# A change to a kernel

A Trainium2 kernel in Tile. Each change is traced through the code before it is run; then its result is given, and at the end why.

## The inputs

From the reference program:

~~~python
D_MODEL = 1024
BATCH = 1
SEQ = 1024
DEPTH = 1
MIX_WIDTH = D_MODEL
DIFF_WIDTH = MIX_WIDTH // 2
RET_WIDTH = MIX_WIDTH - DIFF_WIDTH
N_DIFF_HEADS = 4
DIFF_HEAD_DIM = DIFF_WIDTH // N_DIFF_HEADS // 2
DIFF_V_DIM = 2 * DIFF_HEAD_DIM
N_RET_HEADS = 4
RET_HEAD_DIM = RET_WIDTH // N_RET_HEADS
D_FF = 4 * D_MODEL
Q_BLOCK = 128
RET_CHUNK = 128
NORM_EPS = 1e-5
IN_WIDTH = 3 * DIFF_WIDTH + 4 * RET_WIDTH
kernel_name = "hybrid_diffattn_retention_block"
_first_inputs = setup_inputs
_narrow_inputs = setup_inputs
_drawn_inputs = setup_inputs
def setup_inputs(seed: int = 0) -> dict:
    key = jax.random.key(seed)
    ks = jax.random.split(key, 16)
    f32 = jnp.float32
    def nrm(k, shape, scale):
        return jax.random.normal(k, shape, f32) * scale
    return {
        "x": nrm(ks[0], (BATCH, SEQ, D_MODEL), 1.0),
        "norm1_g": 1.0 + nrm(ks[1], (DEPTH, D_MODEL), 0.02),
        "w_in": nrm(ks[2], (DEPTH, D_MODEL, IN_WIDTH), D_MODEL ** -0.5),
        "lambda_q1": nrm(ks[3], (DEPTH, DIFF_HEAD_DIM), 0.1),
        "lambda_k1": nrm(ks[4], (DEPTH, DIFF_HEAD_DIM), 0.1),
        "lambda_q2": nrm(ks[5], (DEPTH, DIFF_HEAD_DIM), 0.1),
        "lambda_k2": nrm(ks[6], (DEPTH, DIFF_HEAD_DIM), 0.1),
        "diff_norm_g": 1.0 + nrm(ks[7], (DEPTH, DIFF_V_DIM), 0.02),
        "ret_norm_g": 1.0 + nrm(ks[8], (DEPTH, RET_WIDTH), 0.02),
        "w_out": nrm(ks[9], (DEPTH, MIX_WIDTH, D_MODEL), MIX_WIDTH ** -0.5),
        "norm2_g": 1.0 + nrm(ks[10], (DEPTH, D_MODEL), 0.02),
        "w_up": nrm(ks[11], (DEPTH, D_MODEL, D_FF), D_MODEL ** -0.5),
        "w_down": nrm(ks[12], (DEPTH, D_FF, D_MODEL), D_FF ** -0.5),
        "final_norm_g": 1.0 + nrm(ks[13], (D_MODEL,), 0.02),
    }
def setup_inputs(seed=0):
    import zlib
    import numpy as np
    out = dict(_first_inputs(seed))
    spreads = {}
    factors = {'lambda_q1': 4.024,
     'lambda_k1': 2.917,
     'lambda_q2': 8.0,
     'diff_norm_g': 5.299,
     'ret_norm_g': 7.959,
     'norm2_g': 3.582,
     'final_norm_g': 2.733}
    for name, (base, spread) in spreads.items():
        noise = np.random.default_rng([zlib.crc32(name.encode()), seed]).standard_normal(out[name].shape)
        drawn = base * np.exp(spread * noise) if base else spread * noise
        out[name] = __import__('jax').numpy.asarray(drawn.astype(out[name].dtype))
    for name, factor in factors.items():
        out[name] = (out[name] * factor).astype(out[name].dtype)
    return out
def setup_inputs(seed=0):
    out = dict(_narrow_inputs(seed))
    wider = {'lambda_q2': 12.0, 'diff_norm_g': 3.99, 'ret_norm_g': 4.05, 'final_norm_g': 3.07}
    for name, times in wider.items():
        mean = out[name].mean()
        out[name] = (mean + times * (out[name] - mean)).astype(out[name].dtype)
    return out
def setup_inputs(seed=0):
    import zlib
    import numpy as np
    out = dict(_drawn_inputs(seed))
    spreads = {}
    factors = {'lambda_q2': 8.0}
    for name, (base, spread) in spreads.items():
        noise = np.random.default_rng([zlib.crc32(name.encode()), seed]).standard_normal(out[name].shape)
        drawn = base * np.exp(spread * noise) if base else spread * noise
        out[name] = __import__('jax').numpy.asarray(drawn.astype(out[name].dtype))
    for name, factor in factors.items():
        out[name] = (out[name] * factor).astype(out[name].dtype)
    return out
~~~

## The kernel

This version passes the check below.

~~~python
import math
from contextlib import ExitStack
import numpy as np
import concourse.bass as bass
import concourse.tile as tile
from concourse import mybir
from concourse._compat import with_exitstack
F32 = mybir.dt.float32
F32R = mybir.dt.float32r
AF = mybir.ActivationFunctionType
ALU = mybir.AluOpType
P = 128
S = 1024
D = 1024
NB = S // P
KC = D // P
DFF = 4096
NFU = DFF // P
NH = 4
EPS = 1e-5
LAMBDA_INIT = 0.8 - 0.6 * math.exp(-0.3 * 0)
MASKED = -1.0e30
WARM = 10
SLOTS = {"x": 16, "raw": 5, "pair": 12, "m": 5, "p": 4, "tab": 2}
@with_exitstack
def hybrid_block_kernel(
    ctx: ExitStack,
    tc: tile.TileContext,
    xT: bass.AP,
    x: bass.AP,
    w_in: bass.AP,
    w_out: bass.AP,
    w_up: bass.AP,
    w_down: bass.AP,
    gains: bass.AP,
    gf: bass.AP,
    lam_vecs: bass.AP,
    consts: bass.AP,
    decay: bass.AP,
    out: bass.AP,
):
    nc = tc.nc
    PSUM = bass.MemoryType.PSUM
    const = ctx.enter_context(tc.tile_pool(name="const", bufs=1))
    small = ctx.enter_context(tc.tile_pool(name="small", bufs=3))
    wst = ctx.enter_context(tc.tile_pool(name="wst", bufs=1))
    big = ctx.enter_context(tc.tile_pool(name="big", bufs=1))
    psU = ctx.enter_context(tc.tile_pool(name="psU", bufs=2, space=PSUM))
    psS = ctx.enter_context(tc.tile_pool(name="psS", bufs=2, space=PSUM))
    psT = ctx.enter_context(tc.tile_pool(name="psT", bufs=2, space=PSUM))
    def f(t):
        return t.bitcast(F32)
    def slot(tag, name, shape=(P, 1024), dt=F32):
        return big.tile(list(shape), dt, tag=tag, name=name, bufs=SLOTS[tag])
    def tiny(name, n=1):
        return small.tile([P, n], F32, name=name, tag=f"t{n}", bufs=12 if n < 4 else 6)
    def bank(name):
        return psU.tile([P, 512], F32, tag="u", name=name)
    def banks(name):
        return psS.tile([P, S], F32, tag="s", name=name)
    def tbank(name):
        return psT.tile([P, 512], F32, tag="t", name=name)
    def half(i):
        return slice(i * 512, i * 512 + 512)
    def blk(i):
        return slice(i * P, i * P + P)
    def split(hi, lo, src, lo_eng=None):
        nc.scalar.activation(hi, src, AF.Copy)
        (lo_eng or nc.vector).tensor_tensor(lo, src, f(hi), op=ALU.subtract)
    def weight_tiles(name, pool=None):
        raw = wst.tile([P, 1024], F32, tag="wraw", name=f"{name}_raw", bufs=2)
        if pool is None:
            hi = wst.tile([P, 1024], F32R, tag="whi", name=f"{name}_hi", bufs=2)
            lo = wst.tile([P, 1024], F32R, tag="wlo", name=f"{name}_lo", bufs=2)
        else:
            hi, lo = (slot(pool[i], f"{name}_{i}", dt=F32R) for i in range(2))
        return raw, hi, lo
    def weight(src, name, pool=None):
        raw, hi, lo = weight_tiles(name, pool)
        dst = raw if len(src.shape) == 2 else raw.rearrange("p (a b) -> p a b", a=src.shape[1])
        nc.sync.dma_start(dst, src)
        split(hi, lo, raw, nc.gpsimd)
        return hi, lo
    def rsqrt_mean(dst, ssum, n, tmp):
        nc.vector.tensor_scalar(tmp, ssum, 1.0 / n, EPS, op0=ALU.mult, op1=ALU.add)
        nc.gpsimd.tensor_tensor(dst, tmp, nhalf[:, : dst.shape[-1]], op=ALU.pow)
    gains_sb = const.tile([P, 24], F32, name="gains_sb")
    nc.sync.dma_start(gains_sb, gains)
    g1 = gains_sb[:, 0:8]
    dng = const.tile([P, 1], F32, name="dng")
    nc.vector.tensor_scalar(dng, gains_sb[:, 8:9], 1.0 - LAMBDA_INIT, None, op0=ALU.mult)
    rng = gains_sb[:, 9:13]
    g2c = gains_sb[:, 13:21]
    ident = const.tile([P, P], F32, name="ident")
    maskM = const.tile([P, P], F32, name="maskM")
    ones = const.tile([P, P], F32, name="ones")
    nc.gpsimd.memset(ones, 1.0)
    nhalf = const.tile([P, NB], F32, name="nhalf")
    nc.gpsimd.memset(nhalf, -0.5)
    warm = tbank("warm")
    for i in range(WARM):
        nc.tensor.matmul(warm[:, blk(0)], ones, ones, start=True, stop=True)
    xg_hi = [slot("x", f"xg_hi{c}", dt=F32R) for c in range(KC)]
    xg_lo = [slot("x", f"xg_lo{c}", dt=F32R) for c in range(KC)]
    x_raw = [slot("pair", f"xTraw{c}") for c in range(KC)]
    w_units = {u: weight_tiles(f"w_in{u}") for u in (0, 4)}
    def load_x(c, lo_=0, n=S):
        cs = slice(lo_, lo_ + n)
        raw, hi, lo = x_raw[c][:, cs], xg_hi[c][:, cs], xg_lo[c][:, cs]
        nc.sync.dma_start(raw, xT[blk(c), cs])
        nc.scalar.activation(hi, raw, AF.Copy, scale=g1[:, c : c + 1])
        nc.vector.scalar_tensor_tensor(
            lo, raw, g1[:, c : c + 1], f(hi), op0=ALU.mult, op1=ALU.subtract
        )
    def load_w(u, i):
        ws_ = slice(i * 256, i * 256 + 256)
        raw, hi, lo = (t[:, ws_] for t in w_units[u])
        nc.sync.dma_start(raw, w_in[u, :, ws_])
        split(hi, lo, raw, nc.gpsimd)
    load_w(0, 0)
    load_x(0, 0, 512)
    load_w(4, 0)
    load_x(0, 512, 512)
    load_x(1)
    for i in range(1, 4):
        load_w(0, i)
        load_w(4, i)
        load_x(2 * i)
        load_x(2 * i + 1)
    w_units = {u: w_units[u][1:] for u in w_units}
    nc.sync.dma_start(ident, consts[:, 1152:1280])
    ss1 = const.tile([P, NB], F32, name="ss1")
    rstd1 = const.tile([P, NB], F32, name="rstd1")
    rstdB = slot("tab", "rstdB")
    for hf in range(2):
        for b in range(hf * 4, hf * 4 + 4):
            xb = slot("pair", f"xb{b}")
            nc.sync.dma_start(xb, x[blk(b), :])
            nc.scalar.activation(xb, xb, AF.Square, accum_out=ss1[:, b : b + 1])
        if hf == 0:
            w_units[8] = weight(w_in[8], "w_in8", ("p", "p"))
        ts = slice(hf * 4, hf * 4 + 4)
        rsqrt_mean(rstd1[:, ts], ss1[:, ts], D, tiny("ms", 4))
        diag = slot("pair", f"diag{hf}", (P, 4, P))
        for i in range(4):
            b = hf * 4 + i
            nc.vector.tensor_scalar(diag[:, i, :], ident, rstd1[:, b : b + 1], None, op0=ALU.mult)
        pb = tbank(f"rstdB_ps{hf}")
        nc.tensor.matmul(pb, ones, diag.rearrange("p a b -> p (a b)"), start=True, stop=True)
        nc.scalar.activation(rstdB[:, half(hf)], pb, AF.Copy)
    tabD = slot("tab", "tabD")
    nc.sync.dma_start(tabD, consts[:, 0:1024])
    nc.sync.dma_start(maskM, consts[:, 1024:1152])
    lv = slot("p", "lv", (P, 4, 64))
    nc.sync.dma_start(lv, lam_vecs.partition_broadcast(P))
    ld = const.tile([P, 2], F32, name="ld")
    lj = slot("p", "lj", (P, 64))
    for i in range(2):
        nc.vector.tensor_tensor_reduce(
            lj, lv[:, 2 * i, :], lv[:, 2 * i + 1, :], 1.0, 0.0, ALU.mult, ALU.add, ld[:, i : i + 1]
        )
    le = const.tile([P, 2], F32, name="le")
    nc.scalar.activation(le, ld, AF.Exp)
    neglam = const.tile([P, 1], F32, name="neglam")
    nc.vector.tensor_tensor(neglam, le[:, 1:2], le[:, 0:1], op=ALU.subtract)
    nc.vector.tensor_scalar(neglam, neglam, -LAMBDA_INIT, None, op0=ALU.add)
    def proj_matmuls(ps, w, hf, c):
        whi, wlo = w
        for a, r, first, last in (
            (whi, xg_hi, c == 0, False),
            (whi, xg_lo, False, False),
            (wlo, xg_hi, False, c == KC - 1),
        ):
            nc.tensor.matmul(ps, a[:, blk(c)], r[c][:, half(hf)], start=first, stop=last)
    def evacuate(dst, ps, tab, scale):
        if scale is None:
            nc.vector.tensor_tensor(dst, ps, tab, op=ALU.mult)
        else:
            nc.vector.scalar_tensor_tensor(dst, ps, scale, tab, op0=ALU.mult, op1=ALU.mult)
    def unit(u, dst, key, row=None, scale=None):
        w = weight(w_in[u], f"w_in{u}")
        t = slot("raw", f"proj{u}")
        tab = rstdB
        if row is not None:
            tab = t
            nc.sync.dma_start(t, decay[row : row + 1, :].partition_broadcast(P))
            nc.vector.tensor_tensor(t, t, rstdB, op=ALU.mult)
        for hf in range(2):
            ps = bank(f"pj{u}_{hf}")
            for c in range(KC):
                proj_matmuls(ps, w, hf, c)
                if c % 2 and c < KC - 1:
                    yield
            evacuate(t[:, half(hf)], ps, tab[:, half(hf)], scale)
            if hf == 1:
                dst[key] = t
            yield
    def q_scale(h):
        return 2.0 ** (8.0 * (h + 1) / NH) / 8.0
    raws = [dict() for _ in range(2 * NH)]
    def projections():
        for h in range(1, NH):
            yield from unit(h, raws[h], "q", scale=q_scale(h))
            yield from unit(4 + h, raws[h], "k")
            yield from unit(8 + h, raws[h], "v")
        for h in range(NH):
            d = raws[NH + h]
            yield from unit(16 + h, d, "k", row=4 + h)
            yield from unit(12 + h, d, "q", row=h)
            yield from unit(20 + h, d, "v")
            yield from unit(24 + h, d, "g")
    def pair(src, name):
        hi, lo = slot("pair", f"{name}_hi", dt=F32R), slot("pair", f"{name}_lo", dt=F32R)
        split(hi, lo, src)
        return hi, lo
    def to_tokens(src, hi_of, lo_of, name):
        for g in range(2):
            pt = tbank(f"{name}_tr{g}")
            for i in range(4):
                nc.tensor.transpose(pt[:, blk(i)], src[:, blk(g * 4 + i)], ident)
            p4 = pt.rearrange("p (a b) -> p a b", a=4)
            nc.scalar.activation(hi_of(g), p4, AF.Copy)
            nc.vector.tensor_tensor(lo_of(g), p4, f(hi_of(g)), op=ALU.subtract)
    def values(src, name):
        vs = [slot("pair", f"{name}_{g}", (P, 4, 2, P), F32R) for g in range(2)]
        to_tokens(src, lambda g: vs[g][:, :, 0, :], lambda g: vs[g][:, :, 1, :], name)
        return lambda j: vs[j // 4][:, j % 4, :, :].rearrange("p a b -> p (a b)")
    def attention(h, mix):
        slope = 2.0 ** (-8.0 * (h + 1) / NH)
        d = raws[h]
        lower, upper = slice(0, 64), slice(64, 128)
        qt, kt = d.pop("q"), d.pop("k")
        qs = [slot("pair", f"q{h}_{m}", dt=F32R) for m in range(2)]
        ks = [slot("pair", f"k{h}_{m}", dt=F32R) for m in range(2)]
        klo = slot("pair", f"klo{h}", dt=F32R)
        for m, (own, other) in enumerate(((lower, upper), (upper, lower))):
            nc.scalar.activation(qs[m][own, :], qt[own, :], AF.Copy)
            nc.vector.tensor_tensor(
                qs[m][other, :], qt[own, :], f(qs[m][own, :]), op=ALU.subtract
            )
            nc.scalar.activation(ks[m][own, :], kt[own, :], AF.Copy)
            nc.vector.tensor_copy(ks[m][other, :], f(ks[m][own, :]))
            nc.vector.tensor_tensor(klo[own, :], kt[own, :], f(ks[m][own, :]), op=ALU.subtract)
        v = values(d.pop("v"), f"v{h}")
        o = slot("m", f"ao{h}", (P, NB, P))
        ss = tiny("ass", NB)
        rstd = tiny("arstd", NB)
        def scores(t):
            L = (t + 1) * P
            mx, sm = tiny("mx", 2), tiny("sm", 2)
            pm = []
            pss = [banks(f"sc{h}_{t}_{m}") for m in range(2)]
            for lo_ in range(0, L, 512):
                hs = slice(lo_, min(L, lo_ + 512))
                for m in range(2):
                    nc.tensor.matmul(
                        pss[m][:, hs], qs[m][:, blk(t)], ks[m][:, hs], start=True, stop=False
                    )
                for m, ms in enumerate((lower, upper)):
                    nc.tensor.matmul(
                        pss[m][:, hs], qs[m][ms, blk(t)], klo[ms, hs], start=False, stop=True
                    )
            for m in range(2):
                ps = pss[m]
                sb = slot("p", f"p{h}_{t}_{m}")
                nc.vector.tensor_tensor_reduce(
                    sb[:, :L], ps[:, :L], tabD[:, S - L : S], 1.0, -3.0e38,
                    ALU.add, ALU.max, mx[:, m : m + 1],
                )
                nm = tiny("nm")
                nc.vector.tensor_scalar(nm, mx[:, m : m + 1], -slope, None, op0=ALU.mult)
                nc.scalar.activation(
                    sb[:, :L], sb[:, :L], AF.Exp, bias=nm, scale=slope, accum_out=sm[:, m : m + 1]
                )
                pm.append(sb)
            rs = tiny("rs", 2)
            nc.vector.reciprocal(rs, sm)
            cc = tiny("cc")
            nc.vector.tensor_scalar(
                cc, rs[:, 1:2], sm[:, 0:1], neglam, op0=ALU.mult, op1=ALU.mult
            )
            nc.vector.scalar_tensor_tensor(
                pm[0][:, :L], pm[1][:, :L], cc, pm[0][:, :L], op0=ALU.mult, op1=ALU.add
            )
            return pm[0], rs
        def to_keys(t, A):
            parts = []
            for g0 in range(0, t + 1, 4):
                n = min(4, t + 1 - g0)
                pt = tbank(f"at{h}_{t}_{g0}")
                for i in range(n):
                    nc.tensor.transpose(pt[:, blk(i)], A[:, blk(g0 + i)], ident)
                a2 = slot("pair", f"a{h}_{t}_{g0}", (P, 2, 512), F32R)
                ahi, alo = a2[:, 0, : n * P], a2[:, 1, : n * P]
                nc.scalar.activation(ahi, pt[:, : n * P], AF.Copy)
                nc.vector.tensor_tensor(alo, pt[:, : n * P], f(ahi), op=ALU.subtract)
                parts += [(ahi[:, blk(i)], alo[:, blk(i)]) for i in range(n)]
            return parts
        def weighted(t, parts, rs):
            po = tbank(f"av{h}_{t}")
            for j, (ahi, alo) in enumerate(parts):
                nc.tensor.matmul(po[:, :256], ahi, v(j), start=(j == 0), stop=False)
                nc.tensor.matmul(po[:, :256], alo, v(j), start=False, stop=(j == t))
            o1 = small.tile([P, P], F32, name="o1", tag="o", bufs=2)
            nc.scalar.activation(o1, po[:, P:256], AF.Copy, scale=rs[:, 0:1])
            nc.vector.scalar_tensor_tensor(
                o[:, t, :], po[:, 0:P], rs[:, 0:1], o1, op0=ALU.mult, op1=ALU.add
            )
            oj = small.tile([P, P], F32, name="oj", tag="oj", bufs=1)
            nc.scalar.activation(oj, o[:, t, :], AF.Square, accum_out=ss[:, t : t + 1])
        def finish(g):
            gs = slice(g * 4, g * 4 + 4)
            rsqrt_mean(rstd[:, gs], ss[:, gs], P, tiny("ams", 4))
            pt = tbank(f"amt{h}_{g}")
            for i in range(4):
                t = g * 4 + i
                nc.scalar.activation(o[:, t, :], o[:, t, :], AF.Copy, scale=rstd[:, t : t + 1])
                nc.tensor.transpose(pt[:, blk(i)], o[:, t, :], ident)
            nc.scalar.activation(mix[:, half(g)], pt, AF.Copy, scale=dng)
        yield 3
        ahead = scores(0)
        yield 2
        for n in range(len(late)):
            late.pop(0)()
        for t in range(NB):
            A, rs = ahead
            if t + 1 < NB:
                ahead = scores(t + 1)
            parts = to_keys(t, A)
            yield 1.4
            weighted(t, parts, rs)
            if t == 5:
                finish(0)
            yield 1.2
        late.append(lambda: finish(1))
    def retention(h, mix):
        d = raws[NH + h]
        kt = d.pop("k")
        khi, klo = pair(kt, f"k_r{h}")
        qt = d.pop("q")
        qs = [slot("pair", f"q_r{h}_{g}", (P, 4, 2, P), F32R) for g in range(2)]
        for g in range(2):
            q4 = qt[:, half(g)].rearrange("p (a b) -> p a b", a=4)
            split(qs[g][:, :, 0, :], qs[g][:, :, 1, :], q4)
        kd = [slot("pair", f"kd{h}_{i}", (P, NB, P), F32R) for i in range(2)]
        to_tokens(
            kt,
            lambda g: kd[0][:, g * 4 : g * 4 + 4, :],
            lambda g: kd[1][:, g * 4 : g * 4 + 4, :],
            f"kd{h}",
        )
        yield 1.5
        v = values(d.pop("v"), f"v_r{h}")
        yield 2
        gt = d.pop("g")
        sg = slot("tab", f"sg{h}")
        nc.scalar.activation(sg, gt, AF.Sigmoid)
        nc.vector.tensor_tensor(gt, gt, sg, op=ALU.mult)
        o = slot("m", f"ro{h}", (P, NB, P))
        ss = tiny("rss", NB)
        rstd = tiny("rrstd", NB)
        pst = banks(f"state{h}")
        def steps():
            st = None
            step = 0
            for g in range(2):
                ps = banks(f"rs{h}_{g}")
                for i in range(4):
                    c = g * 4 + i
                    q2 = qs[g][:, i, :, :].rearrange("p a b -> p (a b)")
                    o2 = i * 256
                    nc.tensor.matmul(
                        ps[:, o2 : o2 + 256], khi[:, blk(c)], q2, start=(i % 2 == 0), stop=False,
                        skip_group_check=True,
                    )
                    nc.tensor.matmul(
                        ps[:, o2 : o2 + P], klo[:, blk(c)], q2[:, :P], start=False, stop=True,
                        skip_group_check=True,
                    )
                p4 = ps.rearrange("p (a t b) -> p a t b", a=4, t=2)
                w = slot("tab", f"rw{h}_{g}", (P, 4, P))
                nc.scalar.activation(w, p4[:, :, 1, :], AF.Copy)
                nc.vector.tensor_tensor(w, p4[:, :, 0, :], w, op=ALU.add)
                nc.vector.tensor_tensor(
                    w, w, maskM.unsqueeze(1).to_broadcast([P, 4, P]), op=ALU.mult
                )
                a2 = slot("pair", f"ra{h}_{g}", (P, 2, 512), F32R)
                ahi, alo = a2[:, 0, :], a2[:, 1, :]
                split(ahi, alo, w.rearrange("p a b -> p (a b)"))
                yield step
                step += 1
                for i in range(4):
                    c = g * 4 + i
                    po = tbank(f"rp{h}_{c}")[:, :256]
                    if c:
                        for a in range(2):
                            nc.tensor.matmul(po, qs[g][:, i, a, :], st, start=(a == 0), stop=False)
                    nc.tensor.matmul(po, ahi[:, blk(i)], v(c), start=(c == 0), stop=False)
                    nc.tensor.matmul(po, alo[:, blk(i)], v(c), start=False, stop=True)
                    if c < NB - 1:
                        for a in range(2):
                            nc.tensor.matmul(
                                pst[:, :256], kd[a][:, c, :], v(c),
                                start=(c == 0 and a == 0), stop=(a == 1), skip_group_check=True,
                            )
                        s1 = small.tile([P, P], F32, name="s1", tag="s1", bufs=1)
                        nc.scalar.activation(s1, pst[:, P:256], AF.Copy)
                        nc.vector.tensor_tensor(s1, pst[:, :P], s1, op=ALU.add)
                        st = small.tile([P, 256], F32R, name="st", bufs=2, tag="st")
                        split(st[:, :P], st[:, P:], s1)
                    o1 = small.tile([P, P], F32, name="o1", tag="o", bufs=2)
                    nc.scalar.activation(o1, po[:, P:256], AF.Copy)
                    nc.vector.tensor_tensor(o[:, c, :], po[:, 0:P], o1, op=ALU.add)
                    oj = small.tile([P, P], F32, name="oj", tag="oj", bufs=1)
                    nc.scalar.activation(oj, o[:, c, :], AF.Square, accum_out=ss[:, c : c + 1])
                    yield step
                    step += 1
        def finish(g):
            gs = slice(g * 4, g * 4 + 4)
            rsqrt_mean(rstd[:, gs], ss[:, gs], P, tiny("rms", 4))
            pt2 = tbank(f"rmt{h}_{g}")
            for i in range(4):
                c = g * 4 + i
                nc.scalar.activation(o[:, c, :], o[:, c, :], AF.Copy, scale=rstd[:, c : c + 1])
                nc.tensor.transpose(pt2[:, blk(i)], o[:, c, :], ident)
            nc.vector.scalar_tensor_tensor(
                mix[:, half(g)], pt2, rng[:, h : h + 1], gt[:, half(g)], op0=ALU.mult, op1=ALU.mult
            )
        for step in steps():
            yield 3 if step in (0, 5) else 2.25
            if step == 0:
                for n in range(len(late)):
                    late.pop(0)()
            if step == 6:
                finish(0)
        if h < NH - 1:
            late.append(lambda: finish(1))
        else:
            finish(1)
    mixes = {}
    mix_parts = {}
    x1 = {}
    def out_pass(th, ch):
        two = banks(f"op{th}{ch}")
        ps = [two[:, half(0)], two[:, half(1)], bank(f"op{th}{ch}_2"), bank(f"op{th}{ch}_3")]
        for hd in range(2 * NH):
            if hd % 2 == 0:
                src = w_out[hd * P : hd * P + 256, half(ch)].rearrange("(i p) c -> p i c", p=P)
                whi, wlo = weight(src, f"w_out{th}{ch}{hd}")
            if ch == 0:
                m2 = slot("x", f"mx{hd}_{th}", (P, 2, 512), F32R)
                split(m2[:, 0, :], m2[:, 1, :], mixes[hd][:, half(th)])
                mix_parts[hd, th] = (m2[:, 0, :], m2[:, 1, :])
            mhi, mlo = mix_parts[hd, th]
            ws_ = half(hd % 2)
            for b in range(4):
                for m, r, first, last in (
                    (mhi, whi, hd == 0, False),
                    (mlo, whi, False, False),
                    (mhi, wlo, False, hd == 2 * NH - 1),
                ):
                    nc.tensor.matmul(ps[b], m[:, blk(b)], r[:, ws_], start=first, stop=last)
            yield
        for b in range(4):
            xb = x1[th * 4 + b][:, half(ch)]
            nc.vector.tensor_tensor(xb, ps[b], xb, op=ALU.add)
    ps0 = {}
    for hf in range(2):
        ps0[8, hf] = bank(f"pj8_{hf}")
    for u in (0, 4):
        t = banks(f"pj{u}")
        ps0[u, 0], ps0[u, 1] = t[:, half(0)], t[:, half(1)]
    for c in range(KC):
        for u in (0, 4):
            for hf in range(2):
                proj_matmuls(ps0[u, hf], w_units[u], hf, c)
    for u, key, scale in ((0, "q", q_scale(0)), (4, "k", None)):
        t = slot("raw", f"proj{u}")
        for hf in range(2):
            evacuate(t[:, half(hf)], ps0[u, hf], rstdB[:, half(hf)], scale)
        raws[0][key] = t
    t = slot("raw", "proj8")
    for hf in range(2):
        for c in range(KC):
            proj_matmuls(ps0[8, hf], w_units[8], hf, c)
        evacuate(t[:, half(hf)], ps0[8, hf], rstdB[:, half(hf)], None)
    raws[0]["v"] = t
    filler = projections()
    def fill(n=1):
        for _ in range(n):
            next(filler, None)
    def need(h, keys):
        while not all(k in raws[h] for k in keys):
            next(filler)
    late = []
    owed = 8
    def run(chain, rate=1):
        nonlocal owed
        for eighths in chain:
            owed += eighths * rate
            if owed >= 1:
                fill(int(owed))
                owed -= int(owed)
    for h in range(NH):
        need(h, "qkv")
        mixes[h] = slot("m", f"mix{h}")
        run(attention(h, mixes[h]))
    for h in range(NH):
        need(NH + h, "qkvg")
        mixes[NH + h] = slot("p", f"mix{NH + h}")
        if h == NH - 1:
            fill(100)
            filler = out_pass(0, 0)
            owed = 0.5
            run(retention(h, mixes[NH + h]), 0.25)
        else:
            run(retention(h, mixes[NH + h]))
    for b in range(NB):
        x1[b] = slot("raw" if b < 4 else "pair", f"x1_{b}")
        nc.sync.dma_start(x1[b], x[blk(b), :])
    fill(100)
    hh, hl = {}, {}
    ss2 = const.tile([P, NB], F32, name="ss2")
    r2 = const.tile([P, NB], F32, name="r2")
    def second_norm(th):
        for c in range(KC):
            if c % 2 == 0:
                hi2 = slot("x", f"hh{th}{c}", (P, 2, 512), F32R)
                lo2 = slot("x", f"hl{th}{c}", (P, 2, 512), F32R)
            hi, lo = hi2[:, c % 2, :], lo2[:, c % 2, :]
            pt = tbank(f"hT{th}_{c}")
            for i in range(4):
                nc.tensor.transpose(pt[:, blk(i)], x1[th * 4 + i][:, blk(c)], ident)
            nc.scalar.activation(hi, pt, AF.Copy, scale=g2c[:, c : c + 1])
            nc.vector.scalar_tensor_tensor(
                lo, pt, g2c[:, c : c + 1], f(hi), op0=ALU.mult, op1=ALU.subtract
            )
            hh[th, c], hl[th, c] = hi, lo
            yield
        for b in range(th * 4, th * 4 + 4):
            junk = slot("pair", f"sq2_{b}")
            nc.scalar.activation(junk, x1[b], AF.Square, accum_out=ss2[:, b : b + 1])
        ts = slice(th * 4, th * 4 + 4)
        nc.vector.tensor_scalar(r2[:, ts], ss2[:, ts], 1.0 / D, EPS, op0=ALU.mult, op1=ALU.add)
        nc.vector.reciprocal(r2[:, ts], r2[:, ts])
        yield
    w_ups, ups, ws = {}, {}, {}
    def up(u, hf):
        if hf == 0:
            ups[u] = slot("m", f"up_hi{u}", dt=F32R), slot("p", f"up_lo{u}", dt=F32R)
        whi, wlo = w_ups[u]
        ps = bank(f"up{u}_{hf}")
        for c in range(KC):
            hi, lo = hh[hf, c], hl[hf, c]
            for a, r, first, last in (
                (whi, hi, c == 0, False),
                (whi, lo, False, False),
                (wlo, hi, False, c == KC - 1),
            ):
                nc.tensor.matmul(ps, a[:, blk(c)], r, start=first, stop=last)
        t = slot("pair", f"relu{u}_{hf}", (P, 512))
        nc.scalar.activation(t, ps, AF.Relu)
        nc.scalar.activation(t, t, AF.Square)
        split(ups[u][0][:, half(hf)], ups[u][1][:, half(hf)], t)
    def down_matmuls(ps, us, b, hf):
        hs = half(hf)
        for k, u in enumerate(us):
            (uhi, ulo), (whi, wlo) = ups[u], ws[u]
            for a, r, first, stop in (
                (uhi, whi, k == 0, False),
                (ulo, whi, False, False),
                (uhi, wlo, False, k == len(us) - 1),
            ):
                nc.tensor.matmul(ps, a[:, blk(b)], r[:, hs], start=first, stop=stop)
    def down(us, b):
        ps = banks(f"dn{us[0]}_{b}")
        for hf in range(2):
            down_matmuls(ps[:, half(hf)], us, b, hf)
        nc.vector.scalar_tensor_tensor(
            x1[b], ps, r2[:, b : b + 1], x1[b], op0=ALU.mult, op1=ALU.add
        )
    def last_down(us, b):
        halves = [half(0), half(1)] if b == NB - 1 else [slice(0, D)]
        ssum = tiny("sf", 2)
        junk = slot("pair", f"sqf{b}")
        if len(halves) == 1:
            down(us, b)
        for hf, hs in enumerate(halves):
            if len(halves) == 2:
                ps = bank(f"dl{b}_{hf}")
                down_matmuls(ps, us, b, hf)
                nc.vector.scalar_tensor_tensor(
                    x1[b][:, hs], ps, r2[:, b : b + 1], x1[b][:, hs], op0=ALU.mult, op1=ALU.add
                )
            nc.scalar.activation(
                junk[:, hs], x1[b][:, hs], AF.Square, accum_out=ssum[:, hf : hf + 1]
            )
        mf, rf = tiny("mf"), tiny("rf")
        if len(halves) == 2:
            nc.vector.tensor_tensor(ssum[:, 0:1], ssum[:, 0:1], ssum[:, 1:2], op=ALU.add)
        rsqrt_mean(rf, ssum[:, 0:1], D, mf)
        y = slot("m", f"y{b}")
        for hs in halves:
            nc.vector.scalar_tensor_tensor(
                y[:, hs], x1[b][:, hs], rf, gfB[:, hs], op0=ALU.mult, op1=ALU.mult
            )
            nc.sync.dma_start(out[blk(b), hs], y[:, hs])
    def load_up(u):
        if u < NFU:
            w_ups[u] = weight(w_up[u], f"w_up{u}")
    def load_down(u):
        if u < NFU:
            ws[u] = weight(w_down[blk(u), :], f"w_dn{u}", ("pair", "tab" if u % 2 else "pair"))
    for _ in out_pass(0, 1):
        pass
    filler = second_norm(0)
    for ch in range(2):
        for n, _ in enumerate(out_pass(1, ch)):
            fill(n % 2)
    fill()
    load_up(0)
    load_up(1)
    filler = second_norm(1)
    up(0, 0)
    fill(2)
    up(1, 0)
    fill(100)
    load_down(0)
    load_down(1)
    up(0, 1)
    up(1, 1)
    load_up(2)
    gfB = slot("raw", "gfB")
    nc.sync.dma_start(gfB, gf.partition_broadcast(P))
    for c in range(1, NFU // 2 + 1):
        us = (2 * c - 2, 2 * c - 1)
        for b in range(NB):
            (down if c < NFU // 2 else last_down)(us, b)
            if b == 0:
                load_up(2 * c + 1)
            elif b == 2:
                load_down(2 * c)
            elif b == 4:
                load_down(2 * c + 1)
            elif b == 6:
                load_up(2 * c + 2)
            if b % 2 == 1 and c < NFU // 2:
                up(2 * c + b // 4, b // 2 % 2)
def _constants():
    i = np.arange(P)[:, None]
    c = np.arange(S)[None, :]
    dist = (c - (S - P) - i).astype(np.float64)
    tabD = np.where(dist <= 0, dist, MASKED)
    mask = (np.arange(P)[:, None] <= np.arange(P)[None, :]).astype(np.float64)
    consts = np.concatenate([tabD, mask, np.eye(P)], axis=1).astype(np.float32)
    log_g = np.log1p(-np.exp2(-5.0 - np.arange(NH, dtype=np.float64)))[:, None]
    pos = np.arange(S, dtype=np.float64)[None, :]
    decay = np.concatenate(
        [np.exp(log_g * pos), np.exp(-log_g * pos) * P**-0.5], axis=0
    ).astype(np.float32)
    return consts, decay
def _arrays(inputs):
    a = {k: np.asarray(v) for k, v in inputs.items()}
    x = a["x"][0]
    w_in = a["w_in"][0]
    nu = w_in.shape[1] // P
    def units(w):
        n = w.shape[1] // P
        return w.reshape(KC, P, n, P).transpose(2, 1, 0, 3).reshape(n, P, D)
    gains = np.zeros((P, 24), np.float32)
    gains[:, 0:8] = a["norm1_g"][0].reshape(KC, P).T
    gains[:, 8] = a["diff_norm_g"][0]
    gains[:, 9:13] = a["ret_norm_g"][0].reshape(NH, P).T
    gains[:, 13:21] = a["norm2_g"][0].reshape(KC, P).T
    consts, decay = _constants()
    lam = np.stack([a[f"lambda_{n}"][0] for n in ("q1", "k1", "q2", "k2")])
    arrays = {
        "xT": x.T,
        "x": x,
        "w_in": units(w_in),
        "w_out": a["w_out"][0],
        "w_up": units(a["w_up"][0]),
        "w_down": a["w_down"][0],
        "gains": gains,
        "gf": a["final_norm_g"],
        "lam_vecs": lam,
        "consts": consts,
        "decay": decay,
    }
    return {k: np.ascontiguousarray(v) for k, v in arrays.items()}
def kernel(**inputs):
    import concourse.bacc as bacc
    from concourse.bass_utils import run_bass_kernel_spmd
    arrays = _arrays(inputs)
    nc = bacc.Bacc("TRN2", target_bir_lowering=False, num_devices=1)
    args = {
        k: nc.dram_tensor(f"in_{k}", v.shape, mybir.dt.from_np(v.dtype), kind="ExternalInput").ap()
        for k, v in arrays.items()
    }
    out = nc.dram_tensor("out_y", (S, D), F32, kind="ExternalOutput").ap()
    with tile.TileContext(nc) as tc:
        hybrid_block_kernel(tc, **args, out=out)
    r = run_bass_kernel_spmd(nc, [{f"in_{k}": v for k, v in arrays.items()}], core_ids=[0])
    return r.results[0]["out_y"].reshape(1, S, D)
~~~

## The check

Each version is built for the chip and then run in the instruction-level simulator with its race detector on. The run must end, and the outputs must be finite and agree with the reference within bounds. A version can fail by a data race, a semaphore race, a deadlock, NaN or inf, wrong values, a read of memory that it has not written, or a refusal by the build. The simulator fills memory that was never written with NaN and refuses most reads of bytes that still belong to an earlier tile. Tile gives a tile its slot at its first write; tiles of one tag take their slots in the order in which the code first writes them, while other ready work may be reordered; a deadlock over slots is found when the kernel is built.

## Change 1, to the kernel above

~~~diff
--- before.py
+++ after.py
@@ -43,6 +43,7 @@
     PSUM = bass.MemoryType.PSUM
     const = ctx.enter_context(tc.tile_pool(name="const", bufs=1))
     small = ctx.enter_context(tc.tile_pool(name="small", bufs=3))
+    dram = ctx.enter_context(tc.tile_pool(name="dram", bufs=1, space=bass.MemoryType.DRAM))
     wst = ctx.enter_context(tc.tile_pool(name="wst", bufs=1))
     big = ctx.enter_context(tc.tile_pool(name="big", bufs=1))
     psU = ctx.enter_context(tc.tile_pool(name="psU", bufs=2, space=PSUM))
@@ -519,133 +520,291 @@
         x1[b] = slot("raw" if b < 4 else "pair", f"x1_{b}")
         nc.sync.dma_start(x1[b], x[blk(b), :])
     fill(100)
-    hh, hl = {}, {}
-    ss2 = const.tile([P, NB], F32, name="ss2")
+    ss2 = const.tile([P, 2, NB], F32, name="ss2")
     r2 = const.tile([P, NB], F32, name="r2")
+    x1_dram = [dram.tile([P, D], F32, name=f"x1d{b}", tag=f"x1d{b}", bufs=1) for b in range(NB)]
+    hf32, hops = {}, {}
+    def squares(th, ch):
+        for b in range(th * 4, th * 4 + 4):
+            junk = slot("tab", f"sq2_{b}_{ch}", (P, 512))
+            nc.scalar.activation(
+                junk, x1[b][:, half(ch)], AF.Square, accum_out=ss2[:, ch, b : b + 1]
+            )
+    def h_operand(name, src2, tag):
+        hi = slot(tag, f"h{name}_hi", (P, 2, 512), F32R)
+        lo = slot(tag, f"h{name}_lo", (P, 2, 512), F32R)
+        split(hi, lo, src2)
+        return hi, lo
     def second_norm(th):
-        for c in range(KC):
-            if c % 2 == 0:
-                hi2 = slot("x", f"hh{th}{c}", (P, 2, 512), F32R)
-                lo2 = slot("x", f"hl{th}{c}", (P, 2, 512), F32R)
-            hi, lo = hi2[:, c % 2, :], lo2[:, c % 2, :]
-            pt = tbank(f"hT{th}_{c}")
-            for i in range(4):
-                nc.tensor.transpose(pt[:, blk(i)], x1[th * 4 + i][:, blk(c)], ident)
-            nc.scalar.activation(hi, pt, AF.Copy, scale=g2c[:, c : c + 1])
+        ts = slice(th * 4, th * 4 + 4)
+        nc.vector.tensor_tensor(ss2[:, 0, ts], ss2[:, 0, ts], ss2[:, 1, ts], op=ALU.add)
+        rsqrt_mean(r2[:, ts], ss2[:, 0, ts], D, tiny("n2", 4))
+        xn = []
+        for b in range(th * 4, th * 4 + 4):
+            t = slot("pair", f"xn{b}")
+            nc.vector.tensor_scalar(t, x1[b], r2[:, b : b + 1], None, op0=ALU.mult)
+            nc.sync.dma_start(x1_dram[b], x1[b])
+            xn.append(t)
+        yield
+        for kk in range(2):
+            for cp in range(2):
+                t2 = slot("pair" if th == 0 else "m" if kk == 0 else "p", f"hf{th}{kk}{cp}", (P, 2, 512))
+                for i in range(2):
+                    c = kk * 4 + cp * 2 + i
+                    pt = tbank(f"hT{th}_{c}")
+                    for j in range(4):
+                        nc.tensor.transpose(pt[:, blk(j)], xn[j][:, blk(c)], ident)
+                    nc.scalar.activation(t2[:, i, :], pt, AF.Copy, scale=g2c[:, c : c + 1])
+                hf32[kk, th, cp] = t2
+                if th == 0 or kk == 1:
+                    hops[f"B{kk + 1}{th + 1}", cp] = h_operand(f"B{kk + 1}{th + 1}_{cp}", t2, "x")
+                yield
+    def h_sums(cp):
+        b11, b21 = hf32[0, 0, cp], hf32[1, 0, cp]
+        b12, b22 = hf32[0, 1, cp], hf32[1, 1, cp]
+        sub = ALU.subtract
+        nc.vector.tensor_tensor(b11, b12, b11, op=sub)
+        hops["T1", cp] = h_operand(f"T1_{cp}", b11, "pair")
+        nc.vector.tensor_tensor(b12, b22, b12, op=sub)
+        nc.vector.tensor_tensor(b22, b22, b11, op=sub)
+        hops["T2", cp] = h_operand(f"T2_{cp}", b22, "x")
+        hops["T3", cp] = h_operand(f"T3_{cp}", b12, "pair")
+        nc.vector.tensor_tensor(b21, b21, b22, op=sub)
+        hops["T4", cp] = h_operand(f"T4_{cp}", b21, "pair")
+    NP = NFU // 2
+    U_KEYS = ("A11", "S1", "S2", "S4", "S3", "A12", "A22")
+    u_dram = {
+        (k, g): dram.tile([P, 2, 512], F32, name=f"ud_{k}_{g}", tag=f"ud_{k}_{g}", bufs=1)
+        for k in U_KEYS
+        for g in range(NP // 2)
+    }
+    def w_ops(p):
+        ra, rb = (slot("raw", f"wu{2 * p + i}") for i in range(2))
+        nc.sync.dma_start(ra, w_up[2 * p])
+        nc.sync.dma_start(rb, w_up[2 * p + 1])
+        ops = {}
+        hi, lo = (wst.tile([P, 1024], F32R, tag=f"w{n}", name=f"aa_{n}{p}", bufs=2) for n in ("hi", "lo"))
+        split(hi, lo, ra)
+        ops["A11"], ops["A12"] = (hi[:, half(0)], lo[:, half(0)]), (hi[:, half(1)], lo[:, half(1)])
+        yield ops
+        sb = slot("tab", f"ws{p}")
+        tt = nc.vector.tensor_tensor
+        s1, s2 = sb[:, half(1)], sb[:, half(0)]
+        tt(s1, rb[:, half(0)], rb[:, half(1)], op=ALU.add)
+        tt(s2, s1, ra[:, half(0)], op=ALU.subtract)
+        hi, lo = (wst.tile([P, 1024], F32R, tag=f"w{n}", name=f"ss_{n}{p}", bufs=2) for n in ("hi", "lo"))
+        split(hi, lo, sb)
+        ops["S2"], ops["S1"] = (hi[:, half(0)], lo[:, half(0)]), (hi[:, half(1)], lo[:, half(1)])
+        yield
+        tt(rb[:, half(0)], ra[:, half(0)], rb[:, half(0)], op=ALU.subtract)
+        s3 = slot("m", f"s3_{p}", (P, 2, 512), F32R)
+        split(s3[:, 0, :], s3[:, 1, :], rb[:, half(0)])
+        ops["S3"] = s3[:, 0, :], s3[:, 1, :]
+        hi, lo = (wst.tile([P, 1024], F32R, tag="wraw", name=f"as_{n}{p}", bufs=2) for n in ("hi", "lo"))
+        split(hi[:, half(0)], lo[:, half(0)], rb[:, half(1)])
+        ops["A22"] = hi[:, half(0)], lo[:, half(0)]
+        yield
+        tt(ra[:, half(1)], ra[:, half(1)], s2, op=ALU.subtract)
+        split(hi[:, half(1)], lo[:, half(1)], ra[:, half(1)])
+        ops["S4"] = hi[:, half(1)], lo[:, half(1)]
+        yield
+    def up_product(ps, a, bname, first=True, last=True):
+        ahi, alo = a
+        for c in range(4):
+            bhi, blo = (t[:, c % 2, :] for t in hops[bname, c // 2])
+            for l, r, f_, s_ in (
+                (ahi, bhi, c == 0, False),
+                (ahi, blo, False, False),
+                (alo, bhi, False, c == 3),
+            ):
+                nc.tensor.matmul(
+                    ps, l[:, blk(c)], r, start=first and f_, stop=s_, skip_group_check=True
+                )
+    up_state = {}
+    def up_head(p):
+        gen = w_ops(p)
+        ops = next(gen)
+        X = bank(f"upX{p}")
+        YW = banks(f"upYW{p}")
+        Y, W = YW[:, half(0)], YW[:, half(1)]
+        up_product(X, ops["A11"], "B11")
+        sc = slot("raw", f"s{p}", (P, 2, 512))
+        nc.scalar.activation(sc[:, 0, :], X, AF.Copy)
+        up_product(Y, ops["A12"], "B21")
+        ca = slot("p", f"ca{p}")
+        nc.vector.tensor_tensor(ca[:, half(0)], Y, sc[:, 0, :], op=ALU.add)
+        up_state[p] = gen, ops, X, W, sc, ca
+    def up_middle(p):
+        gen, ops, X, W, sc, ca = up_state[p]
+        next(gen)
+        up_product(X, ops["S2"], "T2", first=False)
+        nc.scalar.activation(sc[:, 1, :], X, AF.Copy)
+        up_product(W, ops["S1"], "T1")
+        next(gen)
+        up_product(X, ops["S3"], "T3", first=False)
+        nc.scalar.activation(sc[:, 0, :], X, AF.Copy)
+        nc.vector.tensor_tensor(ca[:, half(1)], W, sc[:, 0, :], op=ALU.add)
+        next(gen)
+    def store(key, p, src):
+        nc.sync.dma_start(u_dram[key, p // 2][:, p % 2, :], src)
+    def relu2(t):
+        nc.scalar.activation(t, t, AF.Relu)
+        nc.scalar.activation(t, t, AF.Square)
+    def up_tail(p):
+        gen, ops, X, W, sc, ca = up_state.pop(p)
+        Z = tbank(f"upZ{p}")
+        up_product(Z, ops["A22"], "T4")
+        cb = slot("m", f"cb{p}")
+        nc.vector.tensor_tensor(cb[:, half(0)], Z, sc[:, 0, :], op=ALU.add)
+        up_product(W, ops["S4"], "B22", first=False)
+        nc.vector.tensor_tensor(cb[:, half(1)], W, sc[:, 1, :], op=ALU.add)
+        relu2(ca)
+        store("A11", p, ca[:, half(0)])
+        store("A22", p, ca[:, half(1)])
+        relu2(cb)
+        store("A12", p, cb[:, half(0)])
+        tt = nc.vector.tensor_tensor
+        a11, a22, a12, a21 = ca[:, half(0)], ca[:, half(1)], cb[:, half(0)], cb[:, half(1)]
+        sa = slot("m", f"sa{p}")
+        sb = slot("p", f"sb{p}")
+        s1, s2, s4 = sa[:, half(0)], sa[:, half(1)], sb[:, half(0)]
+        tt(s1, a21, a22, op=ALU.add)
+        store("S1", p, s1)
+        tt(s2, s1, a11, op=ALU.subtract)
+        store("S2", p, s2)
+        tt(s4, a12, s2, op=ALU.subtract)
+        store("S4", p, s4)
+        tt(sb[:, half(1)], a11, a21, op=ALU.subtract)
+        store("S3", p, sb[:, half(1)])
+    t12 = {}
+    def down_right(key, g):
+        def load(k, n):
+            t = slot("raw", f"dw{key}{g}{k}{n}", (P, 2, 512))
+            nc.sync.dma_start(t, w_down[k, n, g].rearrange("p (a b) -> p a b", a=2))
+            return t
+        sub = ALU.subtract
+        tt = nc.vector.tensor_tensor
+        if key == "B11":
+            return load(0, 0)
+        if key == "T1":
+            b12, b11 = load(0, 1), load(0, 0)
+            t12[g] = t = slot("pair", f"t1_{g}", (P, 2, 512))
+            tt(t, b12, b11, op=sub)
+            return t
+        if key == "T2":
+            b22, t = load(1, 1), t12[g]
+            tt(t, b22, t, op=sub)
+            return t
+        if key == "B22":
+            return load(1, 1)
+        if key == "T3":
+            b22, b12 = load(1, 1), load(0, 1)
+            tt(b12, b22, b12, op=sub)
+            return b12
+        if key == "B21":
+            return load(1, 0)
+        b21 = load(1, 0)
+        tt(b21, b21, t12[g], op=sub)
+        return b21
+    def down_ops(akey, bkey, g):
+        a = slot("raw", f"da{akey}{g}", (P, 2, 512))
+        nc.sync.dma_start(a, u_dram[akey, g])
+        ops = []
+        for n, src in (("a", a), ("b", down_right(bkey, g))):
+            hi = slot("x", f"d{n}hi{akey}{g}", (P, 2, 512), F32R)
+            lo = slot("x", f"d{n}lo{akey}{g}", (P, 2, 512), F32R)
+            split(hi, lo, src)
+            ops += [hi, lo]
+        return ops
+    def down_matmuls(ps, ops, b, first, last):
+        ahi, alo, bhi, blo = ops
+        for j in range(2):
+            for l, r, f_, s_ in (
+                (ahi, bhi, j == 0, False),
+                (ahi, blo, False, False),
+                (alo, bhi, False, j == 1),
+            ):
+                nc.tensor.matmul(
+                    ps, l[:, j, blk(b)], r[:, j, :],
+                    start=first and f_, stop=last and s_, skip_group_check=True,
+                )
+    def add_to(b, hf, ps):
+        xb = x1[b][:, half(hf)]
+        nc.vector.tensor_tensor(xb, ps, xb, op=ALU.add)
+    def final_norm(b):
+        junk = slot("raw", f"sqf{b}")
+        ssum, mf, rf = tiny("sf"), tiny("mf"), tiny("rf")
+        nc.scalar.activation(junk, x1[b], AF.Square, accum_out=ssum)
+        rsqrt_mean(rf, ssum, D, mf)
+        y = slot("raw", f"y{b}")
+        for hf in range(2):
             nc.vector.scalar_tensor_tensor(
-                lo, pt, g2c[:, c : c + 1], f(hi), op0=ALU.mult, op1=ALU.subtract
+                y[:, half(hf)], x1[b][:, half(hf)], rf, gfB[:, half(hf)], op0=ALU.mult, op1=ALU.mult
             )
-            hh[th, c], hl[th, c] = hi, lo
-            yield
-        for b in range(th * 4, th * 4 + 4):
-            junk = slot("pair", f"sq2_{b}")
-            nc.scalar.activation(junk, x1[b], AF.Square, accum_out=ss2[:, b : b + 1])
-        ts = slice(th * 4, th * 4 + 4)
-        nc.vector.tensor_scalar(r2[:, ts], ss2[:, ts], 1.0 / D, EPS, op0=ALU.mult, op1=ALU.add)
-        nc.vector.reciprocal(r2[:, ts], r2[:, ts])
-        yield
-    w_ups, ups, ws = {}, {}, {}
-    def up(u, hf):
-        if hf == 0:
-            ups[u] = slot("m", f"up_hi{u}", dt=F32R), slot("p", f"up_lo{u}", dt=F32R)
-        whi, wlo = w_ups[u]
-        ps = bank(f"up{u}_{hf}")
-        for c in range(KC):
-            hi, lo = hh[hf, c], hl[hf, c]
-            for a, r, first, last in (
-                (whi, hi, c == 0, False),
-                (whi, lo, False, False),
-                (wlo, hi, False, c == KC - 1),
-            ):
-                nc.tensor.matmul(ps, a[:, blk(c)], r, start=first, stop=last)
-        t = slot("pair", f"relu{u}_{hf}", (P, 512))
-        nc.scalar.activation(t, ps, AF.Relu)
-        nc.scalar.activation(t, t, AF.Square)
-        split(ups[u][0][:, half(hf)], ups[u][1][:, half(hf)], t)
-    def down_matmuls(ps, us, b, hf):
-        hs = half(hf)
-        for k, u in enumerate(us):
-            (uhi, ulo), (whi, wlo) = ups[u], ws[u]
-            for a, r, first, stop in (
-                (uhi, whi, k == 0, False),
-                (ulo, whi, False, False),
-                (uhi, wlo, False, k == len(us) - 1),
-            ):
-                nc.tensor.matmul(ps, a[:, blk(b)], r[:, hs], start=first, stop=stop)
-    def down(us, b):
-        ps = banks(f"dn{us[0]}_{b}")
-        for hf in range(2):
-            down_matmuls(ps[:, half(hf)], us, b, hf)
-        nc.vector.scalar_tensor_tensor(
-            x1[b], ps, r2[:, b : b + 1], x1[b], op0=ALU.mult, op1=ALU.add
-        )
-    def last_down(us, b):
-        halves = [half(0), half(1)] if b == NB - 1 else [slice(0, D)]
-        ssum = tiny("sf", 2)
-        junk = slot("pair", f"sqf{b}")
-        if len(halves) == 1:
-            down(us, b)
-        for hf, hs in enumerate(halves):
-            if len(halves) == 2:
-                ps = bank(f"dl{b}_{hf}")
-                down_matmuls(ps, us, b, hf)
-                nc.vector.scalar_tensor_tensor(
-                    x1[b][:, hs], ps, r2[:, b : b + 1], x1[b][:, hs], op0=ALU.mult, op1=ALU.add
-                )
-            nc.scalar.activation(
-                junk[:, hs], x1[b][:, hs], AF.Square, accum_out=ssum[:, hf : hf + 1]
-            )
-        mf, rf = tiny("mf"), tiny("rf")
-        if len(halves) == 2:
-            nc.vector.tensor_tensor(ssum[:, 0:1], ssum[:, 0:1], ssum[:, 1:2], op=ALU.add)
-        rsqrt_mean(rf, ssum[:, 0:1], D, mf)
-        y = slot("m", f"y{b}")
-        for hs in halves:
-            nc.vector.scalar_tensor_tensor(
-                y[:, hs], x1[b][:, hs], rf, gfB[:, hs], op0=ALU.mult, op1=ALU.mult
-            )
-            nc.sync.dma_start(out[blk(b), hs], y[:, hs])
-    def load_up(u):
-        if u < NFU:
-            w_ups[u] = weight(w_up[u], f"w_up{u}")
-    def load_down(u):
-        if u < NFU:
-            ws[u] = weight(w_down[blk(u), :], f"w_dn{u}", ("pair", "tab" if u % 2 else "pair"))
+            nc.sync.dma_start(out[blk(b), half(hf)], y[:, half(hf)])
     for _ in out_pass(0, 1):
         pass
+    squares(0, 0)
+    squares(0, 1)
     filler = second_norm(0)
     for ch in range(2):
         for n, _ in enumerate(out_pass(1, ch)):
             fill(n % 2)
-    fill()
-    load_up(0)
-    load_up(1)
-    filler = second_norm(1)
-    up(0, 0)
-    fill(2)
-    up(1, 0)
+        squares(1, ch)
     fill(100)
-    load_down(0)
-    load_down(1)
-    up(0, 1)
-    up(1, 1)
-    load_up(2)
-    gfB = slot("raw", "gfB")
+    up_head(0)
+    up_head(1)
+    for _ in second_norm(1):
+        pass
+    for cp in range(2):
+        h_sums(cp)
+    for p in range(NP):
+        up_middle(p)
+        if p and p + 1 < NP:
+            up_head(p + 1)
+        up_tail(p)
+    for b in range(NB):
+        x1[b] = slot("m" if b < 5 else "p", f"x1r{b}")
+        nc.sync.dma_start(x1[b], x1_dram[b])
+    gfB = slot("tab", "gfB")
     nc.sync.dma_start(gfB, gf.partition_broadcast(P))
-    for c in range(1, NFU // 2 + 1):
-        us = (2 * c - 2, 2 * c - 1)
-        for b in range(NB):
-            (down if c < NFU // 2 else last_down)(us, b)
-            if b == 0:
-                load_up(2 * c + 1)
-            elif b == 2:
-                load_down(2 * c)
-            elif b == 4:
-                load_down(2 * c + 1)
-            elif b == 6:
-                load_up(2 * c + 2)
-            if b % 2 == 1 and c < NFU // 2:
-                up(2 * c + b // 4, b // 2 % 2)
+    plan = (
+        ("A11", "B11", "X", True, ((0, 0),)),
+        ("S1", "T1", "Y", True, ((1, 1),)),
+        ("S2", "T2", "X", False, ((0, 1),)),
+        ("S4", "B22", "Y", False, ((0, 1),)),
+        ("S3", "T3", "X", False, ((1, 0), (1, 1))),
+        ("A12", "B21", "Y", True, ((0, 0),)),
+        ("A22", "T4", "X", True, ((1, 0),)),
+    )
+    NG = NP // 2
+    LAST = 4
+    ps = {}
+    for i, (ak, bk, which, fresh, adds) in enumerate(plan):
+        if fresh:
+            if which == "X":
+                t = [banks(f"dX{i}_{n}") for n in range(2)]
+                ps[which] = [t[b // 2][:, half(b % 2)] for b in range(4)]
+            else:
+                ps[which] = [bank(f"dY{i}_0"), bank(f"dY{i}_1"), tbank(f"dY{i}_2"), tbank(f"dY{i}_3")]
+        tail = i == len(plan) - 1
+        kept = []
+        for g in range(NG):
+            ops = down_ops(ak, bk, g)
+            if tail and g >= NG - LAST:
+                kept.append((g, ops))
+                continue
+            for b in range(4):
+                down_matmuls(ps[which][b], ops, b, fresh and g == 0, g == NG - 1)
+        for b in range(4):
+            for g, ops in kept:
+                down_matmuls(ps[which][b], ops, b, False, g == NG - 1)
+            for th, hf in adds:
+                add_to(th * 4 + b, hf, ps[which][b])
+            if i == len(plan) - 2:
+                final_norm(b)
+            elif tail:
+                final_norm(4 + b)
 def _constants():
     i = np.arange(P)[:, None]
     c = np.arange(S)[None, :]
@@ -680,7 +839,7 @@
         "w_in": units(w_in),
         "w_out": a["w_out"][0],
         "w_up": units(a["w_up"][0]),
-        "w_down": a["w_down"][0],
+        "w_down": a["w_down"][0].reshape(NFU // 4, 2, 2, P, 2, 512).transpose(2, 4, 0, 3, 1, 5).reshape(2, 2, NFU // 4, P, 1024),
         "gains": gains,
         "gf": a["final_norm_g"],
         "lam_vecs": lam,
~~~

### Trace

**Step 1. The hunks in order.**
- Pools: a DRAM pool `dram` is added.
- Second norm: `ss2` grows to `[P, 2, NB]`. `x1_dram` holds the residual. `squares` uses tag "tab". `second_norm` now normalises with `rsqrt_mean`, writes `xn` in "pair" and writes `hf32` tiles in "pair", "m" or "p". `h_operand` writes hi/lo pairs in "x" or "pair".
- `h_sums`: builds T1 to T4 in place from `hf32`, with operands in "pair" (T1, T3, T4) and "x" (T2).
- Up: `w_ops`, `up_head`, `up_middle` and `up_tail` use raw, tab, m, p, whi, wlo, wraw and PSUM tags u, s, t. Results go to `u_dram`.
- Down: a seven-product plan reads `u_dram` and a re-laid `w_down`, and accumulates in PSUM groups X and Y.
- Driver: two heads, then `second_norm(1)`, `h_sums`, the p loop, the reload of `x1`, and the plan.
- Host: `w_down` is reshaped to `(2, 2, 8, P, 1024)`. `SLOTS` is untouched: x 16, raw 5, pair 12, m 5, p 4, tab 2.

**Step 2. SBUF total, since it is near the limit.** "big" has 44 slots of 4096 bytes, 180224. wst has 6 × 4096 = 24576. const is 96+4+3·512+32+32+32+8+8+4+64+32 = 1848. small is 48+96+96+192+1024+512+512+2048 = 4528. The sum is 211176 bytes. The SBUF page of the Trainium skill leaves about 208 KiB usable, 212992 bytes. Rounding the small tiles up to 32 bytes adds roughly 800. It fits.

**Step 3. Is the seven-product algebra right?** Up: `s1 = rb0+rb1` is A21+A22, `s2 = s1-ra0`, S3 = `ra0-rb0`, S4 = `ra1-s2`. T1 = B12−B11, T2 = B22−T1, T3 = B22−B12, T4 = B21−T2. X runs P1, then +S2T2 (U2, saved in `sc[:, 1]`), then +S3T3 (U3, saved in `sc[:, 0]`). C22 = W + U3 and C21 = Z + U3, where T4's sign makes the addition correct. C12 = (W+S4B22) + U2. All agree.

For down, tokens become rows, so up's C21 is down's A12: `store("A12", p, cb[:, half(0)])` matches, and a21 is `cb[:, half(1)]`, up's C12. The plan's adds (0,0), (1,1), (0,1), (0,1), (1,0)+(1,1), (0,0), (1,0) give the four blocks. The values are right if it runs.

**Step 4. PSUM groups.** X gets `start` only at c==0 of A11. `first=False` products then add where the bits are set, as the PSUM page states. W starts in its own bank with S1. Tag u holds X(p) and X(p+1), two slots; tag s holds two YW tiles, and head(2) comes after tail(0). No trouble here.

**Step 5. Do the two heads overrun "raw"?** First writes: ra0, rb0, s0, ra1, rb1, s1, six against five slots. The `x1_0..3` slots are free once `second_norm(0)` has stored and scaled them. s1 must therefore take a slot that ra0 or rb0 gives up in middle(0). That release needs ws0 (tab), s3_0 (m) and as0 (wraw). In "m", s3_0 follows hf100 and hf101, which need only xn4..7 and tbanks. ca1 in "p" waits on s1, and hf110/hf111 wait behind ca1, yet no release of ra0 or rb0 needs those. Other ready work may pass, so this is a stall and not a cycle.

**Step 6. "x" slots.** Persistent operands are B11, B21, B22 and T2, each hi and lo for two `cp`: 4 × 4 = 16 of 16. `mx*_1` is dead after `out_pass(1, 1)`. T2's source b22 is in "p", outside this tag, so the split needs nothing more from "x". Exactly full, and it closes.

**Step 7. "pair" before `h_sums`.** x1_4..7 (4), xn0..3 (4) and hf000, hf001, hf010, hf011 (4) make 12 of 12. xn4..7 then reuse xn0..3, which their transposes release. x1_4..7 are released after scaling and storing, and xn4..7 after the transposes of `second_norm(1)`. Entering `h_sums`, the four th=0 tiles may be all that is left live: 4 of 12.

**Step 8. "pair" through `h_sums(0)`.** `hops["T1", cp] = h_operand(f"T1_{cp}", b11, "pair")` takes 2, total 6. b11 of cp 0 ends after `tt(b22, b22, b11)` and T1's split: 5. T3 takes 2, total 7; T4 takes 2, total 9. b21 of cp 0 then ends, leaving 8: T1_0, T3_0 and T4_0 (6) plus b11 and b21 of cp 1 (2).

**Step 9. "pair" through `h_sums(1)`.** T1_1 hi and lo: 10. b11 of cp 1 ends after `tt(b22, b22, b11)` and T1's split: 9. T3_1 hi and lo: 11, made of ten T operands and b21. For T4_1, `split(hi, lo, src)` first runs `nc.scalar.activation(hi, src, AF.Copy)`: hi takes slot 12. Then `tensor_tensor(lo, src, f(hi))` must write lo, a thirteenth tile.

Can any of the twelve be released? b21 is `hf32[1, 0, 1]`, whose tag is "pair" because th is 0. It is the `src` of that very instruction, so its release comes after lo is written. The hi tile is read by the same instruction.

The other ten are T1, T3 and T4_0, read by `up_product` for every p from 0 to 15. Could T1 or T3 finish early, with all the middles ahead of T4? YW2 needs YW0's slot in tag s (two slots, YW0 and YW1 held). YW0 ends only in tail(0), since `up_product(W, ops["S4"], "B22", first=False)` and the read of W are there. In code order tail(0) is also where `up_product(Z, ops["A22"], "T4")` stands, but the S4 part alone does not read T4. That argument needs tightening.

**Step 10. The tightening.** s0 in "raw" is read by `cb[:, half(0)]` from Z, and Z reads T4 lo. as0 in "wraw" (two slots, both taken by as_hi0 and as_lo0) holds A22, which Z multiplies by T4: `up_product` reads `blo` of `hops["T4", 1]` for c = 2, 3. So as0 cannot be released before T4_1's lo exists. as1 needs those slots in middle(1), and S4 and A22 of p = 1 need as1. rb1 is not released either, because its A22 split writes as1.

Middle(15)'s reads of T1 and T3 need ra15 and rb15 in "raw", whose five slots fill with s0, ra1, rb1, s1 and at most one more. T1 therefore cannot see its last read, and neither can T3. No "pair" tile can be released. The cycle is closed: lo waits for a slot, and every slot waits on lo, b21's by lo's own read.

**Step 11. Remaining places.** `u_dram` is written in full before the down reads (keys × 8 groups × 2 halves). In down, `t12` lives in 8 "pair" slots. `x1r` takes m 5 and p 3. Nothing earlier than Step 9 stops the build.

**Step 12. Weighing.** The one fault is the count in "pair": 12 persistent operands plus the live source b21 at its final split, against 12 slots. It holds on every schedule, since no order of ready work frees a slot. A deadlock over slots is met at build time, before values matter, so the forecast is a deadlock.

Verdict before the run: it deadlocks (chance of passing: 4 in 100).

### Result

The version deadlocked.

~~~text
DeadlockException: Deadlock detected!
Tile as_hi1_5810 (needed by I-5812, InstActivation from kernel.py::69) is waiting for a slot of tag 'wraw' of pool 'wst' (bufs=2); all of that tag's slots are held by as_hi0_5708, as_lo0_5709.
Tile wu5_5832 (needed by I-5834, InstDMACopy from kernel.py::584) is waiting for a slot of tag 'raw' of pool 'big' (bufs=5); all of that tag's slots are held by s0_5502, s1_5540, wu2_5518, wu3_5519, wu4_5831.
Tile hT4_1_lo_5669 (needed by I-5671, InstTensorTensor from kernel.py::70) is waiting for a slot of tag 'pair' of pool 'big' (bufs=12); all of that tag's slots are held by hT1_0_hi_5633, hT1_0_lo_5634, hT1_1_hi_5653, hT1_1_lo_5654, hT3_0_hi_5643, hT3_0_lo_5644, hT3_1_hi_5663, hT3_1_lo_5664, hT4_0_hi_5648, hT4_0_lo_5649, hT4_1_hi_5668, hf011_5361.
If the tiles on a line above must be live at the same time, raise bufs= for their tag or give some of them another tag.
  line 860, in kernel: with tile.TileContext(nc) as tc:
~~~

## Trying a fix

Step 9 found this fault: hT4_1_lo_5669 is the thirteenth "pair" tile, behind eleven T operands and its source hf011_5361, against bufs=12. The repair tried here is to house one elsewhere. Moving hf011 avoids placing T4_1 lo in "tab" ahead of ws0, which s1, ca1 and hf110 need first.

~~~diff
--- before.py
+++ after.py
@@ -549,5 +549,8 @@
         for kk in range(2):
             for cp in range(2):
-                t2 = slot("pair" if th == 0 else "m" if kk == 0 else "p", f"hf{th}{kk}{cp}", (P, 2, 512))
+                tag = "m" if kk == 0 else "p"
+                if th == 0:
+                    tag = "tab" if kk == 1 and cp == 1 else "pair"
+                t2 = slot(tag, f"hf{th}{kk}{cp}", (P, 2, 512))
                 for i in range(2):
                     c = kk * 4 + cp * 2 + i
~~~

Without hf011, "pair" ends h_sums(1) with exactly twelve T operands, since b11 of cp 1 is released before T4_1. In "tab", hf011 holds one of two slots until T4_1 is split; the square scratch tiles and ws0, ws1 pass through the other. The space total is unchanged. The waits of as_hi1 and wu5 should clear in tail(0). The remaining risk is a later fault in the up or down phase that the deadlock hid. Chance of passing: 87 in 100.

The patched version passed the check.

The run confirms that giving `hf011` a "tab" slot removes the deadlock, and that nothing behind it in the up or down phase fails the check; it was not run on a chip. The patch cures the fault. It gives up some room to overlap `ws0` and `ws1` while `hf011` is held. By the count, splitting T4's operands before T3's in `h_sums`, with the subtractions left in their order, would also stay within 12 slots; that was not run.

## Why change 1 failed

The rule is the message's: a tile waits while all of its tag's slots are held, and a source keeps its slot until the split's lo has been written from it. Before the change, `second_norm` split each transposed block straight from PSUM into tag "x", so no SBUF source stood beside the operands, and none of them lasted in "pair".

On a chip. The build stops while the instructions are being ordered, so no program exists and nothing reaches a chip.

The trace in hindsight. The forecast was right. Steps 9 and 10 decided it, and both conclusions hold: step 9 counted the twelve holders that the message lists, and step 10's account of "wraw" and "raw" matches the other two lines.

The result bears out step 5 in the failing version: `s1` did get a slot, so that wait was a stall and not a cycle. Step 9's first argument, through YW2, was left incomplete, and step 10 replaced it. Step 11's view that nothing earlier than step 9 stops the build agrees with the patched version, which passed. That pass also bears out step 3's algebra, within the bounds of the check.

To carry over. When a change keeps split operands for a whole loop in a tag that also holds their sources, count at each lo write the operands held so far, that lo included, plus every source in the tag that is still live, and compare the largest count with the tag's slots.
